# A change to a kernel

A Trainium2 kernel in raw Bass. Each change is traced through the code before it is run; then its result is given, and at the end why.

## The inputs

From the reference program:

~~~python
D_MODEL = 1024
BATCH = 1
SEQ = 512
DEPTH = 2
CHUNK = 64
EPS = 1e-6
ATT_HEAD_DIM = 64
ATT_Q_HEADS = 8
ATT_KV_HEADS = 2
ATT_GROUP = ATT_Q_HEADS // ATT_KV_HEADS
WINDOW = 128
SGU_BLOCK = 128
SGU_GROUPS = 8
SGU_GROUP_DIM = 64
SGU_WIDTH = SGU_GROUPS * SGU_GROUP_DIM
Q_W = ATT_Q_HEADS * ATT_HEAD_DIM
KV_W = ATT_KV_HEADS * ATT_HEAD_DIM
IN_W = Q_W + 2 * KV_W + 2 * SGU_WIDTH
MIX_W = Q_W + SGU_WIDTH
D_FF = 4 * D_MODEL
kernel_name = "hybrid_swa_sink_alibi_gmlp_block"
_drawn_inputs = setup_inputs
def setup_inputs(seed: int = 0) -> dict:
    key = jax.random.key(seed)
    ks = jax.random.split(key, 12)
    f32 = jnp.float32
    x = jax.random.normal(ks[0], (BATCH, SEQ, D_MODEL), f32)
    norm_mix = 1.0 + 0.05 * jax.random.normal(ks[1], (DEPTH, D_MODEL), f32)
    w_in = jax.random.normal(ks[2], (DEPTH, D_MODEL, IN_W), f32) * D_MODEL ** -0.5
    sinks = 0.5 * jax.random.normal(ks[3], (DEPTH, ATT_Q_HEADS), f32)
    w_s = jax.random.normal(ks[4], (DEPTH, SGU_GROUPS, SGU_BLOCK, SGU_BLOCK), f32) * SGU_BLOCK ** -0.5
    b_s = 1.0 + 0.1 * jax.random.normal(ks[5], (DEPTH, SGU_GROUPS, SGU_BLOCK), f32)
    w_o = jax.random.normal(ks[6], (DEPTH, MIX_W, D_MODEL), f32) * MIX_W ** -0.5
    norm_ffn = 1.0 + 0.05 * jax.random.normal(ks[7], (DEPTH, D_MODEL), f32)
    w_up = jax.random.normal(ks[8], (DEPTH, D_MODEL, D_FF), f32) * D_MODEL ** -0.5
    w_down = jax.random.normal(ks[9], (DEPTH, D_FF, D_MODEL), f32) * D_FF ** -0.5
    norm_final = 1.0 + 0.05 * jax.random.normal(ks[10], (D_MODEL,), f32)
    return {"x": x, "norm_mix": norm_mix, "w_in": w_in, "sinks": sinks,
            "w_s": w_s, "b_s": b_s, "w_o": w_o, "norm_ffn": norm_ffn,
            "w_up": w_up, "w_down": w_down, "norm_final": norm_final}
def setup_inputs(seed=0):
    import zlib
    import numpy as np
    out = dict(_drawn_inputs(seed))
    spreads = {}
    factors = {'sinks': 6.901}
    for name, (base, spread) in spreads.items():
        noise = np.random.default_rng([zlib.crc32(name.encode()), seed]).standard_normal(out[name].shape)
        drawn = base * np.exp(spread * noise) if base else spread * noise
        out[name] = __import__('jax').numpy.asarray(drawn.astype(out[name].dtype))
    for name, factor in factors.items():
        out[name] = (out[name] * factor).astype(out[name].dtype)
    return out
~~~

## The kernel

This version passes the check below. Parts that the changes do not touch are left out, as marked.

~~~python
from contextlib import ExitStack
import concourse.bass as bass
from concourse import mybir
F32 = mybir.dt.float32
F32R = mybir.dt.float32r
ALU = mybir.AluOpType
ACT = mybir.ActivationFunctionType
AX = mybir.AxisListType
P = 128
DEPTH = 2
SEQ = 512
D = 1024
KC = D // P
CHUNK = 64
NCH = SEQ // CHUNK
HD = 64
HQ = 8
NTOK = SEQ // P
GROUPS = 8
FF = 4 * D
QUARTERS = FF // D
EPS = 1e-6
GELU_C = 0.7978845608028654
GELU_A = 0.044715
LOWEST = -3.4028234663852886e38
GV_POS, K_POS, Q_POS, V_POS, U_POS, WO_POS, MLP_POS = 0, 4, 5, 9, 10, 14, 22
PER_QUARTER = 2 * KC
PER_LAYER = MLP_POS + QUARTERS * PER_QUARTER
SLOTS = 4
BANKS = 4
CREDIT = 4
OUT_BY_DVE = 5
WARM = 4
BY_POOL = 3
def slot_of(pos):
    return (pos - MLP_POS) % SLOTS
SLOT_USES = [sum(slot_of(i) == s for i in range(PER_LAYER)) for s in range(SLOTS)]
def landed_value(layer, pos):
    s = slot_of(pos)
    before = sum(slot_of(i) == s for i in range(pos))
    return (layer * SLOT_USES[s] + before + 1) * 16
def mlp_landed_value(layer, quad, s):
    before = sum(slot_of(i) == s for i in range(MLP_POS))
    return (layer * SLOT_USES[s] + before + quad + 1) * 16
def before_in_slot(pos):
    s = slot_of(pos)
    back = [i for i in range(pos) if slot_of(i) == s]
    return back[-1] if back else max(i for i in range(PER_LAYER) if slot_of(i) == s) - PER_LAYER
FM_PER_LAYER = PER_LAYER - K_POS
def fm_of(pos):
    return pos - K_POS
def bank_of(fm):
    return (fm + 2) % BANKS
def before_in_bank(fm):
    if fm >= BANKS:
        return fm - BANKS
    return max(j for j in range(FM_PER_LAYER) if bank_of(j) == bank_of(fm)) - FM_PER_LAYER
C_ORDER = (0, 2, 1, 3)
def build(nc, x, gains, weights, sinks, ws, bs, alibi, ident_in, out):
    with ExitStack() as ctx:
        def sb(name, shape, dt=F32):
            return ctx.enter_context(nc.sbuf_tensor(name, shape, dt))
        def sem(name):
            return ctx.enter_context(nc.semaphore(name))
# ... lines 65 to 67 left out
        xt = sb("xt", [P, KC, SEQ])
        xhi = sb("xhi", [P, KC, SEQ], F32R)
        xlo = sb("xlo", [P, KC, SEQ], F32R)
        ahi = sb("ahi", [P, KC, SEQ], F32R)
        alo = sb("alo", [P, KC, SEQ], F32R)
        sumsq = sb("sumsq", [P, SEQ])
        sq = sb("sq", [P, 2, SEQ])
        rbc = sb("rbc", [P, SEQ])
        diag = sb("diag", [P, NTOK, P])
        rcol = sb("rcol", [P, NTOK])
# ... lines 78 to 89 left out
        ut = sb("ut", [P, 4, SEQ])
# ... lines 91 to 102 left out
        ident = sb("ident", [P, P])
        ones = sb("ones", [P, P])
        eps = sb("eps", [P, 2])
        root = sb("root", [P, 1])
        zero = sb("zero", [P, 1])
        bank = [ctx.enter_context(nc.psum_tensor(f"bank{i}", [P, 512], F32)) for i in range(8)]
# ... lines 109 to 119 left out
        diag_ready = sem("diag_ready")
        r_filled = sem("r_filled")
        rbc_ready = sem("rbc_ready")
        whi_by_pool = sem("whi_by_pool")
        wlo_ready = sem("wlo_ready")
# ... lines 125 to 127 left out
        xlo_ready = sem("xlo_ready")
# ... lines 129 to 170 left out
        out_ready = sem("out_ready")
        out_by_pool = sem("out_by_pool")
        scaled_ready = sem("scaled_ready")
        out_stored = sem("out_stored")
        def sgu_bank(pr):
            return 4 + (pr + 2) % 4
        def mixbuf(pr):
            return (vt if pr % 2 else kt)[:, CHUNK:]
        def group_value(layer, pos):
            return layer * PER_LAYER + (pos + 1 + CREDIT)
        def evicted_value(layer, fm):
            return layer * FM_PER_LAYER + (fm + 1 + CREDIT)
        def final(m):
            return band[:, m // 2, (m % 2) * 4:(m % 2) * 4 + 4, :].rearrange("p n k -> p (n k)")
        block = ctx.enter_context(nc.Block())
        @block.sync
        def _(sp):
            def load(layer, pos, group):
                sp.wait_ge(wlo_ready, group_value(layer, before_in_slot(pos)))
                sp.dma_start(raw[:, slot_of(pos), :], weights[bass.ds(group, 1)].rearrange("a p f -> (a p) f")) \
                    .then_inc(raw_landed[slot_of(pos)], 16)
            with sp.Fori(0, DEPTH) as l:
# ... lines 193 to 203 left out
                with sp.Fori(0, QUARTERS * PER_QUARTER // SLOTS) as quad:
                    for s in range(SLOTS):
                        sp.wait_ge(wlo_ready, l * PER_LAYER + quad * SLOTS + (MLP_POS + s - SLOTS + 1 + CREDIT))
                        group = l * PER_LAYER + quad * SLOTS + (MLP_POS + s)
                        sp.dma_start(raw[:, s, :], weights[bass.ds(group, 1)].rearrange("a p f -> (a p) f")) \
                            .then_inc(raw_landed[s], 16)
            for m in range(OUT_BY_DVE):
                sp.wait_ge(out_ready, m + 1)
                sp.dma_start(out[m], final(m)).then_inc(out_stored, 16)
            sp.wait_ge(out_stored, 16 * KC)
        @block.gpsimd
        def _(pool):
            pool.memset(zero[:, :], 0.0).then_inc(zero_set, 1)
            pool.memset(eps[:, 0:1], EPS)
            pool.memset(eps[:, 1:2], 4 * EPS).then_inc(wlo_ready, CREDIT)
            for m in range(2, KC, 2):
                pool.dma_start(xt[:, m:m + 2, :], x[m:m + 2].rearrange("m p t -> p m t")).then_inc(x_landed[m // 2], 16)
            pool.wait_ge(zero_set, 1)
            def low(slot, cols, ready):
                pool.tensor_tensor(wlo[:, slot, cols], raw[:, slot, cols], whi[:, slot, cols], ALU.subtract) \
                    .then_inc(ready, 1)
            with pool.Fori(0, DEPTH) as l:
                for pos in range(MLP_POS):
                    s = slot_of(pos)
                    if pos < BY_POOL:
# ... lines 229 to 231 left out
                        for h in range(parts):
                            cols = slice(h * (D // parts), (h + 1) * (D // parts))
                            pool.tensor_tensor(whi[:, s, cols], raw[:, s, cols],
                                               zero[:, :].broadcast_to([P, D // parts]), ALU.add) \
                                .then_inc(whi_by_pool, 1)
                            pool.wait_ge(whi_by_pool, l * (BY_POOL + 1) + (pos + 1 + (h if pos == 0 else 1)))
                            if h < parts - 1:
                                low(s, cols, half_ready)
# ... lines 240 to 243 left out
                with pool.Fori(0, QUARTERS * PER_QUARTER // SLOTS) as quad:
                    for s in range(SLOTS):
                        pool.wait_ge(whi_ready, l * (PER_LAYER - BY_POOL) + quad * SLOTS + (MLP_POS + s - BY_POOL + 1))
                        low(s, slice(0, D), wlo_ready)
            pool.wait_ge(rbc_ready, 2 * DEPTH + 1)
            for m in range(OUT_BY_DVE, KC):
                pool.wait_ge(scaled_ready, m - OUT_BY_DVE + 1)
                pool.tensor_tensor(final(m), gv[:, m - OUT_BY_DVE, :], rbc[:, :], ALU.mult).then_inc(out_by_pool, 1)
        @block.tensor
        def _(pe):
            def products(pos, lay, q, hi, lo, before_chunk=None, order=range(KC)):
                s = slot_of(pos)
                o = bank[bank_of(fm_of(pos))][:, :]
                pe.wait_ge(wlo_ready, lay * PER_LAYER + q * PER_QUARTER + (pos + 1 + CREDIT))
                for kc in order:
                    if before_chunk:
                        before_chunk(kc)
                    wc = slice(kc * P, (kc + 1) * P)
                    pe.matmul(o, wlo[:, s, wc], hi[:, kc, :], start=(kc == order[0]), stop=False)
                    pe.matmul(o, whi[:, s, wc], hi[:, kc, :], start=False, stop=False)
                    mm = pe.matmul(o, whi[:, s, wc], lo[:, kc, :], start=False, stop=(kc == order[-1]))
                mm.then_inc(group_done, 1)
            def statistics(norm, columns):
                pe.wait_ge(sumsq_steps, norm * (KC - 1) + (KC - 1))
                for t in range(NTOK):
                    mm = pe.matmul(columns[:, t:t + 1], sumsq[:, t * P:(t + 1) * P], ones[:, 0:1],
                                   start=True, stop=True)
                mm.then_inc(stat_filled, 1)
            def spread(norm, row):
                pe.wait_ge(diag_ready, norm + 1)
                for t in range(NTOK):
                    mm = pe.matmul(row[:, t * P:(t + 1) * P], ones[:, :], diag[:, t, :], start=True, stop=True)
                mm.then_inc(r_filled, 1)
            def bank_free(lay, fm):
                pe.wait_ge(evicted, evicted_value(lay, before_in_bank(fm)))
            pe.wait_ge(ones_set, 2)
            pe.wait_ge(diag_zeroed, 1)
            for i in range(WARM):
                pe.matmul(bank[7][:, :], ones[:, :], diag[:, :, :].rearrange("p t k -> p (t k)"),
                          start=True, stop=True)
            with pe.Fori(0, DEPTH) as l:
                for s4 in range(4):
                    pos = GV_POS + s4
                    s = slot_of(pos)
                    steps = [(t, b) for b in range(2) for t in range(NTOK)]
                    if s4 == 3:
                        steps.sort()
                    for t, b in steps:
# ... lines 292 to 295 left out
                        elif t == 0 and (s4 == 0 or b == 0):
                            pe.wait_ge(wlo_ready, group_value(l, pos))
                        if t == 0:
                            pe.wait_ge(xlo_ready, l * (2 * KC) + (kc + 1))
                        o = bank[4 + t][:, :]
                        pe.matmul(o, xhi[:, kc, tok], wlo[:, s, wc], start=(kc == 0), stop=False)
                        pe.matmul(o, xhi[:, kc, tok], whi[:, s, wc], start=False, stop=False)
                        mm = pe.matmul(o, xlo[:, kc, tok], whi[:, s, wc], start=False, stop=(kc == KC - 1))
                        if s4 == 3 and b == 1 and t < NTOK - 1:
                            mm.then_inc(gv_done, 1)
                    mm.then_inc(group_done, 1)
                bank_free(l, 3)
                statistics(2 * l, bank[1])
                def project(pos):
                    fm = fm_of(pos)
                    if fm in (2, 3):
                        pe.wait_ge(rbc_ready, 2 * l + 1)
                    else:
                        bank_free(l, fm)
                    products(pos, l, 0, xhi, xlo)
                def scores(ci):
                    c = C_ORDER[ci]
                    half, tp = c // 2, c % 2
                    part = slice(half * HD, (half + 1) * HD)
                    pe.wait_ge(evicted, evicted_value(l, fm_of(Q_POS) + 2 * tp + 1))
                    for nh in range(2):
                        f = 2 * ci + nh
                        if f < 4:
                            pe.wait_ge(square_ready, l * 8 + (f + 1))
                        else:
                            pe.wait_ge(scores_taken, l * 8 + (f - 4 + 1))
                        for n in range(4 * nh, 4 * nh + 4):
                            mm = pe.matmul(bank[4 + f % 4][:, (n % 4) * P:(n % 4 + 1) * P],
                                           qt[part, n, 2 * tp:2 * tp + 2, :].rearrange("p t q -> p (t q)"),
                                           kt[part, n * CHUNK:n * CHUNK + P], start=True, stop=True)
                        mm.then_inc(scores_filled, 1)
                def turn_probs(ci):
                    c = C_ORDER[ci]
                    pe.wait_ge(probs_ready, l * 4 + (ci + 1))
                    for nh in range(2):
                        f = 2 * ci + nh
                        if ci == 0:
                            pe.wait_ge(scores_taken, l * 8 + (6 + nh + 1))
                        elif ci == 1:
                            pe.wait_ge(vband_taken, l * 2 + (nh + 1))
                        else:
                            pe.wait_ge(sgu_taken, l * 4 + (f - 4 + 1))
                        for n in range(4 * nh, 4 * nh + 4):
                            mm = pe.transpose(bank[4 + (f + 2) % 4][:, (n % 4) * P:(n % 4 + 1) * P],
                                              band[:, c, n, :], ident[:, :])
                        mm.then_inc(pt_filled, 1)
# ... lines 347 to 360 left out
                for nh in range(2):
# ... lines 362 to 365 left out
                    mm.then_inc(vband_filled, 1)
                project(U_POS + 1)
                turn_probs(0)
                turn_probs(1)
                project(U_POS + 2)
                def mix_positions(pr):
                    pe.wait_ge(pt_taken, l * 8 + (pr + 1))
                    for t in range(NTOK):
                        for r in range(2):
                            g = 2 * pr + r
                            mm = pe.matmul(bank[sgu_bank(pr)][r * HD:(r + 1) * HD, t * P:(t + 1) * P],
                                           gv[:, t, g * HD:(g + 1) * HD], wst[:, g, :], start=True, stop=True)
                    mm.then_inc(sgu_filled, 1)
                pe.wait_ge(gate_landed, l * 64 + 64)
                pe.wait_ge(zeros_set, 1)
                pe.wait_ge(vn_ready, l * 4 + 4)
                mix_positions(0)
                mix_positions(1)
                project(U_POS + 3)
                mix_positions(2)
                mix_positions(3)
                turn_probs(2)
                turn_probs(3)
                pe.wait_ge(pt_taken, l * 8 + 8)
                for b in range(4):
                    for n in range(2 * b, 2 * b + 2):
                        for half in range(2):
                            part = slice(half * HD, (half + 1) * HD)
                            mm = pe.matmul(bank[4 + b][part, (n % 2) * 256:(n % 2 + 1) * 256],
                                           vband[:, n, part], band[:, 2 * half:2 * half + 2, n, :],
                                           start=True, stop=True)
                    mm.then_inc(pv_filled, 1)
                def mixed(kc):
                    if kc == 0:
                        pe.wait_ge(att_lo, l * 4 + 4)
                    if kc >= 4:
                        pe.wait_ge(sgu_lo, l * 4 + (kc - 4 + 1))
                for m in range(KC):
                    pos = WO_POS + m
                    bank_free(l, fm_of(pos))
                    products(pos, l, 0, ahi, alo, mixed if m == 0 else None, order=(4, 5, 6, 7, 0, 1, 2, 3))
                def mlp_group(q, pos, hi, lo, before_chunk=None):
                    pe.wait_ge(evicted, l * FM_PER_LAYER + q * PER_QUARTER + (fm_of(pos) - BANKS + 1 + CREDIT))
                    products(pos, l, q, hi, lo, before_chunk)
                def rest_of_quarter(q):
                    for m in range(1, KC):
                        mlp_group(q, MLP_POS + m, xhi, xlo)
                    for m in range(KC):
                        mlp_group(q, MLP_POS + KC + m, ahi, alo,
                                  (lambda kc: pe.wait_ge(hid_lo, l * (QUARTERS * KC) + q * KC + (kc + 1)))
                                  if m == 0 else None)
                mlp_group(0, MLP_POS, xhi, xlo, lambda kc: pe.wait_ge(xlo_ready, l * (2 * KC) + (KC + kc + 1)))
                statistics(2 * l + 1, bank[4])
                spread(2 * l + 1, bank[5])
                with pe.Fori(0, QUARTERS - 1) as q:
                    rest_of_quarter(q)
                    mlp_group(q, MLP_POS + PER_QUARTER, xhi, xlo)
                rest_of_quarter(QUARTERS - 1)
            statistics(2 * DEPTH, bank[4])
            spread(2 * DEPTH, bank[5])
        @block.scalar
        def _(act):
            def high(l, pos, q=0):
                s = slot_of(pos)
                if pos < MLP_POS:
                    act.wait_ge(raw_landed[s], landed_value(l, pos))
                    act.wait_ge(group_done, group_value(l, before_in_slot(pos)))
                else:
                    k = pos - MLP_POS
                    act.wait_ge(raw_landed[s], l * (16 * SLOT_USES[s]) + q * (16 * PER_QUARTER // SLOTS)
                                + mlp_landed_value(0, k // SLOTS, s))
                    act.wait_ge(group_done, l * PER_LAYER + q * PER_QUARTER
                                + (pos - SLOTS + 1 + CREDIT))
                act.activation(whi[:, s, :], raw[:, s, :], ACT.Copy).then_inc(whi_ready, 1)
            def norm_chunk(norm, m, gain_col):
                act.mul(xhi[:, m, :], xt[:, m, :], gain_col).then_inc(xhi_ready, 1)
                dst = sumsq[:, :] if m == 0 else sq[:, m % 2, :]
                if m >= 3:
                    act.wait_ge(sumsq_steps, norm * (KC - 1) + (m - 2))
                act.activation(dst, xt[:, m, :], ACT.Square).then_inc(sq_ready, 1)
            def std(norm, columns):
                act.activation(root[:, :], eps[:, 0:1], ACT.Sqrt)
                act.wait_ge(stat_filled, norm + 1)
                act.activation(rcol[:, :], columns[:, 0:NTOK], ACT.Sqrt, scale=1.0 / D, bias=eps[:, 0:1]) \
                    .then_inc(std_ready, 1)
            def take_spread(norm, row):
                act.wait_ge(r_filled, norm + 1)
                act.copy(rbc[:, :], row[:, :]).then_inc(rbc_ready, 1)
            act.dma_start(gain[:, :], gains).then_inc(gain_landed, 16)
            act.dma_start(xt[:, 0:2, :], x[0:2].rearrange("m p t -> p m t")).then_inc(x_landed[0], 16)
            act.wait_ge(gain_landed, 16)
            act.wait_ge(wlo_ready, CREDIT)
            for m in range(KC):
                act.wait_ge(x_landed[m // 2], 16)
                norm_chunk(0, m, gain[:, m:m + 1])
            act.dma_start(ident[:, :], ident_in).then_inc(const_landed, 16)
            act.dma_start(bias[:, :, :, :].rearrange("p c a k -> p (c a k)"), alibi).then_inc(const_landed, 16)
            for r in range(2):
                src = sinks[:, r].rearrange("(a l) c -> a (l c)", a=1).broadcast_to([HD, DEPTH * 4])
                act.dma_start(sink[r * HD:(r + 1) * HD, :], src).then_inc(const_landed, 16)
            with act.Fori(0, DEPTH) as l:
                def softmax(ci):
                    c = C_ORDER[ci]
                    act.wait_ge(negmax_ready, l * 4 + (ci + 1))
                    for n in range(NCH):
                        act.activation(band[:, c, n, :], band[:, c, n, :], ACT.Exp, bias=negmax[:, c, n:n + 1],
                                       accum_out=den[:, c, n:n + 1])
                    act.wait_ge(sinkarg_ready, l * 4 + (ci + 1))
                    act.activation(sinkexp[:, c, :], sinkarg[:, c, :], ACT.Exp).then_inc(exps_done, 1)
                def square_gate(t):
                    if t < NTOK - 1:
                        act.wait_ge(gv_done, l * 3 + (t + 1))
                    else:
                        act.wait_ge(group_done, group_value(l, GV_POS + 3))
                    if t >= 2:
                        act.wait_ge(gelu_ready, l * 8 + (t - 1))
                    act.mul(z[:, t % 2, :], bank[4 + t][:, :], rcol[:, t:t + 1])
                    act.activation(pp[:, t % 2, :], bank[4 + t][:, :], ACT.Square, scale=rcol[:, t:t + 1]) \
                        .then_inc(square_ready, 1)
                def tanh(k):
                    act.wait_ge(poly_ready, l * 8 + (k + 1))
                    act.activation(pp[:, k % 2, :], pp[:, k % 2, :], ACT.Tanh, scale=GELU_C * GELU_A) \
                        .then_inc(tanh_ready, 1)
                def centred_square(t):
                    act.wait_ge(centred, l * 4 + (t + 1))
                    if t >= 2:
                        act.wait_ge(gvar_ready, l * 4 + (t - 1))
                    act.activation(sq[:, t % 2, :], gv[:, t, :], ACT.Square).then_inc(csq_ready, 1)
                def take_turned(ci):
                    c = C_ORDER[ci]
                    for f in range(2 * ci, 2 * ci + 2):
                        act.wait_ge(pt_filled, l * 8 + (f + 1))
                        act.copy(band[:, c, 4 * (f % 2):4 * (f % 2) + 4, :],
                                 bank[4 + (f + 2) % 4][:, :].rearrange("p (n k) -> p n k", n=4)).then_inc(pt_taken, 1)
                def product_high(pr):
                    act.wait_ge(sgu_ready, l * 4 + (pr + 1))
                    act.copy(ahi[:, 4 + pr, :], sq[:, pr % 2, :]).then_inc(sgu_hi, 1)
                def gelu_u(c):
                    act.wait_ge(evicted, evicted_value(l, fm_of(U_POS) + c))
                    act.wait_ge(gelu_ready, l * 8 + (c + 3))
                    act.activation(pp[:, c % 2, :], z[:, c % 2, :], ACT.Square).then_inc(square_ready, 1)
                    tanh(4 + c)
                for pos in range(3, 7):
                    high(l, pos)
                std(2 * l, bank[1])
                high(l, 7)
                act.wait_ge(rcol_ready, 2 * l + 1)
                square_gate(0)
                square_gate(1)
                tanh(0)
                take_spread(2 * l, bank[0])
                high(l, 8)
                square_gate(2)
                tanh(1)
                centred_square(0)
                high(l, 9)
                square_gate(3)
                tanh(2)
# ... lines 524 to 536 left out
                softmax(2)
                high(l, 14)
                for nh in range(2):
                    act.wait_ge(vband_filled, l * 2 + (nh + 1))
                    act.copy(vband[:, 4 * nh:4 * nh + 4, :],
                             bank[4 + nh][:, :].rearrange("p (n k) -> p n k", n=4)).then_inc(vband_taken, 1)
                gelu_u(0)
                softmax(3)
                high(l, 15)
                gelu_u(1)
                take_turned(0)
                take_turned(1)
                high(l, 16)
                gelu_u(2)
                for pr in range(2):
                    product_high(pr)
                high(l, 17)
                gelu_u(3)
                take_turned(2)
                take_turned(3)
                for pr in range(2, 4):
                    product_high(pr)
                for b in range(4):
                    act.wait_ge(pv_filled, l * 4 + (b + 1))
                    act.copy(ahi[:, 0:4, b * P:(b + 1) * P].rearrange("p t (n q) -> p t n q", n=2),
                             bank[4 + b][:, :].rearrange("p (n t q) -> p t n q", n=2, t=4)).then_inc(att_hi, 1)
                for m in range(KC):
                    act.wait_ge(evicted, evicted_value(l, fm_of(WO_POS + m)))
                    norm_chunk(2 * l + 1, m, gain[:, bass.ds(l * (2 * KC) + (KC + m), 1)])
                    high(l, WO_POS + m + 4)
                def hidden_high(q, m):
                    act.wait_ge(hid_ready, l * (QUARTERS * KC) + q * KC + (m + 1))
                    act.copy(ahi[:, m % KC, :], pp[:, m % 2, :]).then_inc(hid_hi, 1)
                    high(l, MLP_POS + m + 4, q)
                def rest_of_quarter(q, last):
                    for m in range(1, KC):
                        hidden_high(q, m)
                    for m in range(KC):
                        if last:
                            act.wait_ge(evicted, l * FM_PER_LAYER + q * PER_QUARTER
                                        + (fm_of(MLP_POS + KC + m) + 1 + CREDIT))
                            norm_chunk(2 * l + 2, m, gain[:, bass.ds(l * (2 * KC) + (2 * KC + m), 1)])
                        if not last or m < KC - 4:
                            high(l, MLP_POS + KC + m + 4, q)
                def next_first(q):
                    act.wait_ge(hid_ready, l * (QUARTERS * KC) + q * KC + (KC + 1))
                    act.copy(ahi[:, 0, :], pp[:, 0, :]).then_inc(hid_hi, 1)
                    high(l, MLP_POS + PER_QUARTER + 4, q)
                std(2 * l + 1, bank[4])
# ... lines 586 to 591 left out
            for m in range(OUT_BY_DVE, KC):
                g = gain[:, 2 * DEPTH * KC + m:2 * DEPTH * KC + m + 1]
                act.mul(gv[:, m - OUT_BY_DVE, :], xt[:, m, :], g).then_inc(scaled_ready, 1)
            std(2 * DEPTH, bank[4])
            take_spread(2 * DEPTH, bank[5])
            for m in range(OUT_BY_DVE, KC):
                act.wait_ge(out_by_pool, m - OUT_BY_DVE + 1)
                act.dma_start(out[m], final(m)).then_inc(out_stored, 16)
        @block.vector
        def _(dve):
            def norm_low(norm, m, gain_col):
                dve.wait_ge(xhi_ready, norm * KC + (m + 1))
                dve.scalar_tensor_tensor(xlo[:, m, :], xt[:, m, :], gain_col, xhi[:, m, :],
                                         ALU.mult, ALU.subtract).then_inc(xlo_ready, 1)
            def add_square(norm, m):
                if m >= 1:
                    dve.wait_ge(sq_ready, norm * KC + (m + 1))
                    if m >= 2:
                        dve.wait_ge(sumsq_steps, norm * (KC - 1) + (m - 1))
                    dve.tensor_tensor(sumsq[:, :], sumsq[:, :], sq[:, m % 2, :], ALU.add).then_inc(sumsq_steps, 1)
            def rms(norm):
                dve.wait_ge(std_ready, norm + 1)
                dve.reciprocal(rcol[:, :], rcol[:, :]).then_inc(rcol_ready, 1)
                dve.wait_ge(rcol_ready, norm + 1)
                dve.tensor_tensor(diag[:, :, :], ident[:, :].rearrange("p (a k) -> p a k", a=1).broadcast_to([P, NTOK, P]),
                                  rcol[:, :].rearrange("p (t a) -> p t a", a=1).broadcast_to([P, NTOK, P]),
                                  ALU.mult).then_inc(diag_ready, 1)
            dve.memset(wst[P // 2:P, :, 0:P // 2], 0.0).then_inc(zeros_set, 1)
            dve.memset(diag[:, :, :], 0.0).then_inc(diag_zeroed, 1)
            dve.memset(ones[:, :], 1.0).then_inc(ones_set, 1)
            dve.memset(kt[:, 0:CHUNK], 0.0).then_inc(ones_set, 1)
            dve.memset(vt[:, 0:CHUNK], 0.0).then_inc(group_done, CREDIT)
            dve.memset(sinkarg[:, :, :], 0.0).then_inc(evicted, CREDIT)
            dve.wait_ge(gain_landed, 16)
            for m in range(KC):
                dve.wait_ge(x_landed[m // 2], 16)
                norm_low(0, m, gain[:, m:m + 1])
                add_square(0, m)
            dve.wait_ge(const_landed, 16 * 4)
            with dve.Fori(0, DEPTH) as l:
                def scaled(pos, dst):
                    by_chunk = lambda ap: ap.rearrange("p (n q) -> p n q", n=NCH)
                    dve.wait_ge(group_done, group_value(l, pos))
                    dve.tensor_tensor(dst, by_chunk(bank[bank_of(fm_of(pos))][:, :]), by_chunk(rbc[:, :]),
                                      ALU.mult).then_inc(evicted, 1)
                def scores(ci):
                    c = C_ORDER[ci]
                    for f in range(2 * ci, 2 * ci + 2):
                        dve.wait_ge(scores_filled, l * 8 + (f + 1))
                        src = bank[4 + f % 4]
                        first = 1 if f % 2 == 0 else 0
                        if first:
                            dve.scalar_tensor_tensor(band[:, c, 0, :], src[:, 0:P], HD ** -0.5, bias[:, c, 1, :],
                                                     ALU.mult, ALU.add)
                        n0 = 4 * (f % 2)
                        dve.scalar_tensor_tensor(
                            band[:, c, n0 + first:n0 + 4, :],
                            src[:, first * P:].rearrange("p (n k) -> p n k", k=P), HD ** -0.5,
                            bias[:, c, 0:1, :].broadcast_to([P, 4 - first, P]), ALU.mult, ALU.add) \
                            .then_inc(scores_taken, 1)
                    dve.wait_ge(scores_taken, l * 8 + (2 * ci + 2))
                    dve.tensor_reduce(rowmax[:, c, :], band[:, c, :, :], AX.X, ALU.max).then_inc(rowmax_ready, 1)
                    dve.wait_ge(rowmax_ready, l * 4 + (ci + 1))
                    s_col = sink_now[:, c:c + 1]
                    dve.tensor_scalar(negmax[:, c, :], rowmax[:, c, :], s_col, -1.0, ALU.max, ALU.mult) \
                        .then_inc(negmax_ready, 1)
                    dve.wait_ge(negmax_ready, l * 4 + (ci + 1))
                    dve.tensor_scalar(sinkarg[:, c, :], negmax[:, c, :], s_col, None, ALU.add).then_inc(sinkarg_ready, 1)
                def normalise(ci):
                    c = C_ORDER[ci]
                    dve.wait_ge(exps_done, l * 4 + (ci + 1))
                    dve.tensor_tensor(dsum[:, c, :], den[:, c, :], sinkexp[:, c, :], ALU.add).then_inc(dsum_ready, 1)
                    dve.wait_ge(dsum_ready, l * 4 + (ci + 1))
                    dve.reciprocal(rden[:, c, :], dsum[:, c, :]).then_inc(rden_ready, 1)
                    dve.wait_ge(rden_ready, l * 4 + (ci + 1))
                    dve.tensor_tensor(band[:, c, :, :], band[:, c, :, :],
                                      rden[:, c, :].rearrange("p (n a) -> p n a", a=1).broadcast_to([P, NCH, P]),
                                      ALU.mult).then_inc(probs_ready, 1)
                def poly(k):
                    dve.wait_ge(square_ready, l * 8 + (k + 1))
                    dve.scalar_tensor_tensor(pp[:, k % 2, :], pp[:, k % 2, :], 1.0 / GELU_A, z[:, k % 2, :],
                                             ALU.add, ALU.mult).then_inc(poly_ready, 1)
                def gate(k, dst):
                    dve.wait_ge(tanh_ready, l * 8 + (k + 1))
                    dve.scalar_tensor_tensor(dst, pp[:, k % 2, :], 1.0, z[:, k % 2, :],
                                             ALU.add, ALU.mult).then_inc(gelu_ready, 1)
                def by_group(ap):
                    return ap.rearrange("p (g c) -> p g c", g=GROUPS)
                def centre(t):
                    dve.wait_ge(gelu_ready, l * 8 + (t + 1))
                    dve.tensor_reduce(gsum[:, t, :], by_group(gv[:, t, :]), AX.X, ALU.add).then_inc(gsum_ready, 1)
                    dve.wait_ge(gsum_ready, l * 4 + (t + 1))
                    dve.scalar_tensor_tensor(
                        by_group(gv[:, t, :]), gsum[:, t, :].rearrange("p (g a) -> p g a", a=1).broadcast_to([P, GROUPS, HD]),
                        -1.0 / HD, by_group(gv[:, t, :]), ALU.mult, ALU.add).then_inc(centred, 1)
                def variance(t):
                    dve.wait_ge(csq_ready, l * 4 + (t + 1))
                    dve.tensor_reduce(gvar[:, t, :], by_group(sq[:, t % 2, :]), AX.X, ALU.add).then_inc(gvar_ready, 1)
                def normed_gates():
                    dve.wait_ge(gstd_ready, l + 1)
                    dve.reciprocal(grstd[:, :, :], grstd[:, :, :]).then_inc(grstd_ready, 1)
                    dve.wait_ge(grstd_ready, l + 1)
                    for t in range(NTOK):
                        dve.tensor_tensor(by_group(gv[:, t, :]), by_group(gv[:, t, :]),
                                          grstd[:, t, :].rearrange("p (g a) -> p g a", a=1).broadcast_to([P, GROUPS, HD]),
                                          ALU.mult).then_inc(vn_ready, 1)
                def take(ap):
                    return ap.rearrange("p (n q) -> p n q", n=NCH)
                dve.tensor_copy(sink_now[:, :], sink[:, bass.ds(l * 4, 4)]).then_inc(sink_taken, 1)
# ... lines 701 to 705 left out
                centre(0)
                dve.wait_ge(rbc_ready, 2 * l + 1)
                scaled(K_POS, take(kt[:, CHUNK:]))
                poly(2)
# ... lines 710 to 742 left out
                gate(6, ut[:, 2, :])
                def sgu_low(pr):
                    dve.wait_ge(sgu_hi, l * 4 + (pr + 1))
                    dve.tensor_tensor(alo[:, 4 + pr, :], sq[:, pr % 2, :], ahi[:, 4 + pr, :], ALU.subtract) \
                        .then_inc(sgu_lo, 1)
                def mixed(pr):
                    dve.wait_ge(sgu_filled, l * 4 + (pr + 1))
                    dve.tensor_tensor(mixbuf(pr).rearrange("p (t i) -> p t i", t=NTOK),
                                      bank[sgu_bank(pr)][:, :].rearrange("p (t i) -> p t i", t=NTOK),
                                      bsb[:, pr:pr + 1, :].broadcast_to([P, NTOK, P]), ALU.add).then_inc(sgu_taken, 1)
                def product(pr):
                    dve.wait_ge(gelu_ready, l * 8 + (4 + pr + 1))
                    dve.wait_ge(sgu_taken, l * 4 + (pr + 1))
                    dve.scalar_tensor_tensor(sq[:, pr % 2, :], mixbuf(pr), 0.5, ut[:, pr, :],
                                             ALU.mult, ALU.mult).then_inc(sgu_ready, 1)
                mixed(0)
                mixed(1)
                product(0)
                product(1)
                sgu_low(0)
                sgu_low(1)
                scaled(U_POS + 3, take(z[:, 1, :]))
                poly(7)
                mixed(2)
                mixed(3)
                gate(7, ut[:, 3, :])
                product(2)
                product(3)
                sgu_low(2)
                sgu_low(3)
                for b in range(4):
                    dve.wait_ge(att_hi, l * 4 + (b + 1))
                    a = slice(b * P, (b + 1) * P)
                    dve.tensor_tensor(alo[:, 0:4, a].rearrange("p t (n q) -> p t n q", n=2),
                                      bank[4 + b][:, :].rearrange("p (n t q) -> p t n q", n=2, t=4),
                                      ahi[:, 0:4, a].rearrange("p t (n q) -> p t n q", n=2),
                                      ALU.subtract).then_inc(att_lo, 1)
                def residual(q, pos, m):
                    dve.wait_ge(group_done, l * PER_LAYER + q * PER_QUARTER + (pos + 1 + CREDIT))
                    dve.tensor_tensor(xt[:, m, :], bank[bank_of(fm_of(pos))][:, :], xt[:, m, :], ALU.add) \
                        .then_inc(evicted, 1)
                def ffn_low(m):
                    norm_low(2 * l + 1, m, gain[:, bass.ds(l * (2 * KC) + (KC + m), 1)])
                def next_norm(m):
                    add_square(2 * l + 2, m)
                    norm_low(2 * l + 2, m, gain[:, bass.ds(l * (2 * KC) + (2 * KC + m), 1)])
                for m in range(KC):
                    residual(0, WO_POS + m, m)
                    if m >= 1:
                        ffn_low(m - 1)
# ... lines 793 to 797 left out
                def hidden_low(q, m):
                    dve.wait_ge(hid_hi, l * (QUARTERS * KC) + q * KC + (m + 1))
                    dve.tensor_tensor(alo[:, m % KC, :], pp[:, m % 2, :], ahi[:, m % KC, :], ALU.subtract) \
                        .then_inc(hid_lo, 1)
                def hidden(q, m, low_before=None):
                    pos = MLP_POS + m if m < KC else MLP_POS + PER_QUARTER
                    dve.wait_ge(group_done, l * PER_LAYER + q * PER_QUARTER + (pos + 1 + CREDIT))
                    dve.tensor_tensor(z[:, m % 2, :], bank[bank_of(fm_of(pos))][:, :], rbc[:, :], ALU.mult) \
                        .then_inc(evicted, 1)
                    if low_before is not None:
                        hidden_low(q, low_before)
                    dve.wait_ge(evicted, l * FM_PER_LAYER + q * PER_QUARTER + (fm_of(pos) + 1 + CREDIT))
                    dve.scalar_tensor_tensor(pp[:, m % 2, :], z[:, m % 2, :], 0.0, z[:, m % 2, :],
                                             ALU.max, ALU.mult).then_inc(hid_ready, 1)
                def rest_of_quarter(q, last):
                    for m in range(1, KC):
                        hidden(q, m, m - 1)
                    hidden_low(q, KC - 1)
                    for m in range(KC):
                        residual(q, MLP_POS + KC + m, m)
                        if last and m >= 1:
                            next_norm(m - 1)
                    if last:
                        next_norm(KC - 1)
                rms(2 * l + 1)
                dve.wait_ge(rbc_ready, 2 * l + 2)
                hidden(0, 0)
                with dve.Fori(0, QUARTERS - 1) as q:
                    rest_of_quarter(q, False)
                    hidden(q, KC)
                rest_of_quarter(QUARTERS - 1, True)
            rms(2 * DEPTH)
            dve.wait_ge(rbc_ready, 2 * DEPTH + 1)
            for m in range(OUT_BY_DVE):
                g = gain[:, 2 * DEPTH * KC + m:2 * DEPTH * KC + m + 1]
                dve.scalar_tensor_tensor(final(m), xt[:, m, :], g, rbc[:, :], ALU.mult, ALU.mult).then_inc(out_ready, 1)
def kernel(**inputs):
    import numpy as np
    import concourse.bacc as bacc
    from concourse.bass_utils import run_bass_kernel_spmd as run
    a = {k: np.asarray(v) for k, v in inputs.items()}
    L = DEPTH
    qw, kvw, sw = HQ * HD, 2 * HD, GROUPS * HD
    rows = lambda w: w.reshape(L, KC, P, -1)
    tiles = lambda w: rows(w).reshape(L, KC, P, -1, P).transpose(0, 3, 2, 1, 4).reshape(L, -1, P, D)
    w_in = a["w_in"]
    q_cols = w_in[:, :, :qw].reshape(L, D, 2, 4, HD).transpose(0, 1, 3, 2, 4).reshape(L, D, qw)
    at = [qw, qw + kvw, qw + 2 * kvw, qw + 2 * kvw + sw, qw + 2 * kvw + 2 * sw]
    k_cols, v_cols, u_cols, gv_cols = (w_in[:, :, s:e] for s, e in zip(at, at[1:]))
    gv_part = rows(gv_cols).reshape(L, 4, 2, P, sw).transpose(0, 1, 3, 2, 4).reshape(L, 4, P, D)
    w_o = a["w_o"]
    att_rows = w_o[:, :qw].reshape(L, 2, 4, HD, D).transpose(0, 2, 1, 3, 4).reshape(L, qw, D)
    wo = np.concatenate([att_rows, w_o[:, qw:]], axis=1)
    up = tiles(a["w_up"]).reshape(L, QUARTERS, KC, P, D)
    down = a["w_down"].reshape(L, QUARTERS, KC, P, KC, P).transpose(0, 1, 4, 3, 2, 5).reshape(L, QUARTERS, KC, P, D)
    mlp = np.concatenate([up, down], axis=2).reshape(L, -1, P, D)
    stream = np.concatenate([gv_part, tiles(k_cols), tiles(q_cols), tiles(v_cols), tiles(u_cols), tiles(wo), mlp],
                            axis=1).reshape(L * PER_LAYER, P, D)
    norms = np.stack([a["norm_mix"][0], a["norm_ffn"][0], a["norm_mix"][1], a["norm_ffn"][1], a["norm_final"]])
    dist = np.abs(np.arange(CHUNK)[:, None] + CHUNK - np.arange(P)[None, :])
    alibi = np.zeros((2, CHUNK, 4, 2, P), np.float32)
    for c in range(4):
        for r in range(2):
            head = 4 * (c // 2) + 2 * (c % 2) + r
            alibi[r, :, c, 0] = alibi[r, :, c, 1] = -(2.0 ** (-8.0 * (head + 1) / HQ)) * dist
    alibi[:, :, :, 1, :CHUNK] = LOWEST
    arrays = {
        "x_in": a["x"][0].T.reshape(KC, P, SEQ),
        "gains_in": norms.reshape(5, KC, P).transpose(2, 0, 1).reshape(P, 5 * KC),
        "weights_in": stream,
        "sinks_in": a["sinks"].reshape(L, 4, 2).transpose(2, 0, 1),
        "ws_in": a["w_s"].transpose(0, 3, 1, 2),
        "bs_in": a["b_s"].reshape(L, 4, 2, P).transpose(2, 0, 1, 3),
        "alibi_in": alibi.reshape(P, 8 * P),
        "ident_in": np.eye(P, dtype=np.float32),
    }
    arrays = {k: np.ascontiguousarray(v) for k, v in arrays.items()}
    nc = bacc.Bacc("TRN2", target_bir_lowering=False, num_devices=1)
    ap = {k: nc.dram_tensor(k, v.shape, mybir.dt.from_np(v.dtype), kind="ExternalInput").ap()
          for k, v in arrays.items()}
    out = nc.dram_tensor("out_t", (KC, P, SEQ), F32, kind="ExternalOutput").ap()
    build(nc, ap["x_in"], ap["gains_in"], ap["weights_in"], ap["sinks_in"].rearrange("r l c -> l r c"), ap["ws_in"],
          ap["bs_in"].rearrange("r l c i -> l r c i"), ap["alibi_in"], ap["ident_in"], out)
    r = run(nc, [arrays], core_ids=[0])
    return np.ascontiguousarray(r.results[0]["out_t"].reshape(D, SEQ).T).reshape(1, SEQ, D)
~~~

## The check

Each version is built for the chip and then run in the instruction-level simulator with its race detector on. The run must end, and the outputs must be finite and agree with the reference within bounds. A version can fail by a data race, a semaphore race, a deadlock, NaN or inf, wrong values, a read of memory that it has not written, or a refusal by the build. The simulator fills memory that was never written with NaN and refuses most reads of bytes that still belong to an earlier tile.

## Change 1, to the kernel above

~~~diff
--- before.py
+++ after.py
@@ -270,8 +270,8 @@
                                    start=True, stop=True)
                 mm.then_inc(stat_filled, 1)
             def spread(norm, row):
-                pe.wait_ge(diag_ready, norm + 1)
                 for t in range(NTOK):
+                    pe.wait_ge(diag_ready, norm * NTOK + (t + 1))
                     mm = pe.matmul(row[:, t * P:(t + 1) * P], ones[:, :], diag[:, t, :], start=True, stop=True)
                 mm.then_inc(r_filled, 1)
             def bank_free(lay, fm):
@@ -306,13 +306,13 @@
                     mm.then_inc(group_done, 1)
                 bank_free(l, 3)
                 statistics(2 * l, bank[1])
-                def project(pos):
+                def project(pos, before_chunk=None):
                     fm = fm_of(pos)
                     if fm in (2, 3):
                         pe.wait_ge(rbc_ready, 2 * l + 1)
                     else:
                         bank_free(l, fm)
-                    products(pos, l, 0, xhi, xlo)
+                    products(pos, l, 0, xhi, xlo, before_chunk)
                 def scores(ci):
                     c = C_ORDER[ci]
                     half, tp = c // 2, c % 2
@@ -379,13 +379,14 @@
                 pe.wait_ge(gate_landed, l * 64 + 64)
                 pe.wait_ge(zeros_set, 1)
                 pe.wait_ge(vn_ready, l * 4 + 4)
-                mix_positions(0)
-                mix_positions(1)
-                project(U_POS + 3)
-                mix_positions(2)
-                mix_positions(3)
-                turn_probs(2)
-                turn_probs(3)
+                for pr in range(4):
+                    mix_positions(pr)
+                def turn_others(kc):
+                    if kc == 2:
+                        turn_probs(2)
+                    if kc == 5:
+                        turn_probs(3)
+                project(U_POS + 3, turn_others)
                 pe.wait_ge(pt_taken, l * 8 + 8)
                 for b in range(4):
                     for n in range(2 * b, 2 * b + 2):
@@ -403,7 +404,7 @@
                 for m in range(KC):
                     pos = WO_POS + m
                     bank_free(l, fm_of(pos))
-                    products(pos, l, 0, ahi, alo, mixed if m == 0 else None, order=(4, 5, 6, 7, 0, 1, 2, 3))
+                    products(pos, l, 0, ahi, alo, mixed if m == 0 else None, order=(4, 5, 6, 0, 1, 2, 3, 7))
                 def mlp_group(q, pos, hi, lo, before_chunk=None):
                     pe.wait_ge(evicted, l * FM_PER_LAYER + q * PER_QUARTER + (fm_of(pos) - BANKS + 1 + CREDIT))
                     products(pos, l, q, hi, lo, before_chunk)
@@ -414,8 +415,11 @@
                         mlp_group(q, MLP_POS + KC + m, ahi, alo,
                                   (lambda kc: pe.wait_ge(hid_lo, l * (QUARTERS * KC) + q * KC + (kc + 1)))
                                   if m == 0 else None)
-                mlp_group(0, MLP_POS, xhi, xlo, lambda kc: pe.wait_ge(xlo_ready, l * (2 * KC) + (KC + kc + 1)))
-                statistics(2 * l + 1, bank[4])
+                def first_up(kc):
+                    pe.wait_ge(xlo_ready, l * (2 * KC) + (KC + kc + 1))
+                    if kc == KC - 1:
+                        statistics(2 * l + 1, bank[4])
+                mlp_group(0, MLP_POS, xhi, xlo, first_up)
                 spread(2 * l + 1, bank[5])
                 with pe.Fori(0, QUARTERS - 1) as q:
                     rest_of_quarter(q)
@@ -453,8 +457,9 @@
                 act.copy(rbc[:, :], row[:, :]).then_inc(rbc_ready, 1)
             act.dma_start(gain[:, :], gains).then_inc(gain_landed, 16)
             act.dma_start(xt[:, 0:2, :], x[0:2].rearrange("m p t -> p m t")).then_inc(x_landed[0], 16)
+            act.wait_ge(wlo_ready, CREDIT)
+            act.activation(root[:, :], eps[:, 0:1], ACT.Square)
             act.wait_ge(gain_landed, 16)
-            act.wait_ge(wlo_ready, CREDIT)
             for m in range(KC):
                 act.wait_ge(x_landed[m // 2], 16)
                 norm_chunk(0, m, gain[:, m:m + 1])
@@ -500,10 +505,12 @@
                 def product_high(pr):
                     act.wait_ge(sgu_ready, l * 4 + (pr + 1))
                     act.copy(ahi[:, 4 + pr, :], sq[:, pr % 2, :]).then_inc(sgu_hi, 1)
-                def gelu_u(c):
+                def gelu_square(c):
                     act.wait_ge(evicted, evicted_value(l, fm_of(U_POS) + c))
                     act.wait_ge(gelu_ready, l * 8 + (c + 3))
                     act.activation(pp[:, c % 2, :], z[:, c % 2, :], ACT.Square).then_inc(square_ready, 1)
+                def gelu_u(c):
+                    gelu_square(c)
                     tanh(4 + c)
                 for pos in range(3, 7):
                     high(l, pos)
@@ -548,18 +555,23 @@
                 take_turned(1)
                 high(l, 16)
                 gelu_u(2)
-                for pr in range(2):
-                    product_high(pr)
-                high(l, 17)
-                gelu_u(3)
+                product_high(0)
+                product_high(1)
                 take_turned(2)
+                product_high(2)
                 take_turned(3)
-                for pr in range(2, 4):
-                    product_high(pr)
-                for b in range(4):
+                def attended_high(b):
                     act.wait_ge(pv_filled, l * 4 + (b + 1))
                     act.copy(ahi[:, 0:4, b * P:(b + 1) * P].rearrange("p t (n q) -> p t n q", n=2),
                              bank[4 + b][:, :].rearrange("p (n t q) -> p t n q", n=2, t=4)).then_inc(att_hi, 1)
+                gelu_square(3)
+                attended_high(0)
+                tanh(7)
+                attended_high(1)
+                attended_high(2)
+                attended_high(3)
+                product_high(3)
+                high(l, 17)
                 for m in range(KC):
                     act.wait_ge(evicted, evicted_value(l, fm_of(WO_POS + m)))
                     norm_chunk(2 * l + 1, m, gain[:, bass.ds(l * (2 * KC) + (KC + m), 1)])
@@ -613,9 +625,9 @@
                 dve.wait_ge(std_ready, norm + 1)
                 dve.reciprocal(rcol[:, :], rcol[:, :]).then_inc(rcol_ready, 1)
                 dve.wait_ge(rcol_ready, norm + 1)
-                dve.tensor_tensor(diag[:, :, :], ident[:, :].rearrange("p (a k) -> p a k", a=1).broadcast_to([P, NTOK, P]),
-                                  rcol[:, :].rearrange("p (t a) -> p t a", a=1).broadcast_to([P, NTOK, P]),
-                                  ALU.mult).then_inc(diag_ready, 1)
+                for t in range(NTOK):
+                    dve.tensor_scalar(diag[:, t, :], ident[:, :], rcol[:, t:t + 1], None, ALU.mult) \
+                        .then_inc(diag_ready, 1)
             dve.memset(wst[P // 2:P, :, 0:P // 2], 0.0).then_inc(zeros_set, 1)
             dve.memset(diag[:, :, :], 0.0).then_inc(diag_zeroed, 1)
             dve.memset(ones[:, :], 1.0).then_inc(ones_set, 1)
@@ -755,28 +767,32 @@
                     dve.wait_ge(sgu_taken, l * 4 + (pr + 1))
                     dve.scalar_tensor_tensor(sq[:, pr % 2, :], mixbuf(pr), 0.5, ut[:, pr, :],
                                              ALU.mult, ALU.mult).then_inc(sgu_ready, 1)
-                mixed(0)
-                mixed(1)
-                product(0)
-                product(1)
-                sgu_low(0)
-                sgu_low(1)
-                scaled(U_POS + 3, take(z[:, 1, :]))
-                poly(7)
-                mixed(2)
-                mixed(3)
-                gate(7, ut[:, 3, :])
-                product(2)
-                product(3)
-                sgu_low(2)
-                sgu_low(3)
-                for b in range(4):
+                def attended_low(b):
                     dve.wait_ge(att_hi, l * 4 + (b + 1))
                     a = slice(b * P, (b + 1) * P)
                     dve.tensor_tensor(alo[:, 0:4, a].rearrange("p t (n q) -> p t n q", n=2),
                                       bank[4 + b][:, :].rearrange("p (n t q) -> p t n q", n=2, t=4),
                                       ahi[:, 0:4, a].rearrange("p t (n q) -> p t n q", n=2),
                                       ALU.subtract).then_inc(att_lo, 1)
+                mixed(0)
+                mixed(1)
+                product(0)
+                product(1)
+                sgu_low(0)
+                mixed(2)
+                sgu_low(1)
+                mixed(3)
+                product(2)
+                sgu_low(2)
+                scaled(U_POS + 3, take(z[:, 1, :]))
+                poly(7)
+                attended_low(0)
+                gate(7, ut[:, 3, :])
+                attended_low(1)
+                product(3)
+                attended_low(2)
+                attended_low(3)
+                sgu_low(3)
                 def residual(q, pos, m):
                     dve.wait_ge(group_done, l * PER_LAYER + q * PER_QUARTER + (pos + 1 + CREDIT))
                     dve.tensor_tensor(xt[:, m, :], bank[bank_of(fm_of(pos))][:, :], xt[:, m, :], ALU.add) \
@@ -827,10 +843,10 @@
                     hidden(q, KC)
                 rest_of_quarter(QUARTERS - 1, True)
             rms(2 * DEPTH)
-            dve.wait_ge(rbc_ready, 2 * DEPTH + 1)
+            dve.wait_ge(r_filled, 2 * DEPTH + 1)
             for m in range(OUT_BY_DVE):
                 g = gain[:, 2 * DEPTH * KC + m:2 * DEPTH * KC + m + 1]
-                dve.scalar_tensor_tensor(final(m), xt[:, m, :], g, rbc[:, :], ALU.mult, ALU.mult).then_inc(out_ready, 1)
+                dve.scalar_tensor_tensor(final(m), xt[:, m, :], g, bank[5][:, :], ALU.mult, ALU.mult).then_inc(out_ready, 1)
 def kernel(**inputs):
     import numpy as np
     import concourse.bacc as bacc
~~~

### Trace

1. Hunks in order.
- `spread`: waits on `diag_ready` per block, at `norm * NTOK + (t + 1)`.
- `project`: passes `before_chunk` through.
- PE: four `mix_positions` first, then U_POS+3 with `turn_probs(2)` and `turn_probs(3)` at kc 2 and 5.
- Output projection: order becomes 4,5,6,0,1,2,3,7.
- First up group: `statistics` into bank 4 before chunk 7.
- ACT start: a Square of `eps` into `root`, and two waits swapped.
- `gelu_u` is split; the ACT tail is reordered and `high(l, 17)` moves last.
- `rms`: four `tensor_scalar` writes of `diag`, four increments.
- DVE tail is reordered around `sq`, `kt`/`vt`, `alo` and banks 4 to 7.
- Final DVE output: waits on `r_filled` and reads `bank[5]` instead of `rbc`.

2. Does `diag_ready` count right? Each `rms` now adds 4. Norm 0 waits 1..4, norm 1 waits 5..8 and norm 4 waits 17..20. Each block has its own increment. `rcol` is guarded by `dve.wait_ge(rcol_ready, norm + 1)`. The operands `ident` and `rcol[:, t:t + 1]` are fp32 SBUF, a legal pointer scalar. Rewriting `diag` for norm n+1 requires `std_ready`, hence `stat_filled` from a PE group issued after the earlier spread. Matmuls complete in program order, so that reuse is ordered.

3. Do the early `mix_positions` overwrite live banks? `sgu_bank` gives 6, 7, 4, 5 for pr 0..3. `turn_probs(0)` and `turn_probs(1)` used f=0..3, also banks 6, 7, 4, 5. Each mix waits `pt_taken >= l*8 + pr + 1`, so the copy that emptied that bank is done. `turn_probs(2)` has f=4,5, banks 6 and 7, and waits `sgu_taken` 1 and 2; `turn_probs(3)` has banks 4 and 5 and waits 3 and 4. Each matches the `mixed(pr)` read of the same bank.

4. Do transposes inside the U_POS+3 group clear its partial sum? Position 13 has fm 9 and bank (9+2)%4 = 3. The transposes use banks 4 to 7, and the has_written bits are cleared per bank, so bank 3 keeps its sum. `bank_free(l, 9)` waits for fm 5, the last user of bank 3.

5. Is there a cycle in the tail? PE cannot finish position 13 until `sgu_taken` 4 and `probs_ready` 4. DVE reaches `mixed(3)` after `sgu_low(0)` and `sgu_low(1)`, which need `sgu_hi` 1 and 2. ACT gives these after `gelu_u(2)`, whose partner is `gate(6)`, ahead of `mixed(0)`. The `normalise` calls lie in omitted lines; none is printed after `gate(6)`, so they are not moved by the diff. ACT's `take_turned(2)` needs `pt_filled` 6, then `product_high(2)` needs `sgu_ready` 3 from DVE `product(2)`. That needs no later ACT work: `gelu_ready` 7 and `sgu_taken` 3 are met. `take_turned(3)` then follows `turn_probs(3)`, and group 13 ends.

6. Continuing: DVE `scaled(U_POS + 3)` gives `evicted`; ACT `gelu_square(3)` gives `square_ready` 8; DVE `poly(7)` gives `poly_ready` 8. ACT `attended_high(0)` needs `pv_filled` 1, which PE gives after `pt_taken` 8. DVE `attended_low(0)` follows `att_hi` 1, then ACT `tanh(7)` releases `gate(7)`. ACT goes on to `att_hi` 4; DVE does `product(3)`, `sgu_ready` 4; ACT `product_high(3)` gives `sgu_hi` 4; DVE `sgu_low(3)` ends the chain. No wait points backward.

7. Could `high(l, 17)` placed last starve PE? Position 17 is slot 3 after position 13. PE needs it at output m=3. Its m=0 needs `sgu_lo` 4, which comes from `product_high(3)`, ahead of `high(l, 17)` on ACT. The order closes.

8. Buffer reuse on DVE: `mixed(2)` rewrites `kt` after `product(0)` read it, and `mixed(3)` rewrites `vt` after `product(1)`. `product(2)` rewrites `sq[:, 0]` after `sgu_low(0)`, which waited `sgu_hi` 1, so ACT's read is finished too. `product(3)` rewrites `sq[:, 1]` after `sgu_low(1)`. `gelu_square(3)` rewrites `pp[:, 1]` under `gelu_ready` l*8+6, after `gate(5)`.

9. Output order: start is at kc 4 and stop at kc 7. Waits are `sgu_lo` 1, 2, 3, then `att_lo` 4, then `sgu_lo` 4, each before its chunk.

10. `statistics` inside the first up group: that group has fm 18, bank 0; the statistics go to bank 4. Bank 4's last DVE read, `attended_low(0)`, is behind PE's `att_lo` wait. `sumsq_steps` comes from residuals and squares that need the output groups, not this one; the exact DVE lines are left out. ACT start: `eps` is read after `wlo_ready` CREDIT, the same guard under which `std` reads it; `root` is reused only by ACT.

11. Final hunk. DVE: `dve.wait_ge(r_filled, 2 * DEPTH + 1)`, value 5, then five `scalar_tensor_tensor` reads of `bank[5][:, :]`. ACT: `take_spread(2 * DEPTH, bank[5])` does `act.wait_ge(r_filled, norm + 1)`, also 5, then `act.copy(rbc[:, :], row[:, :])` from bank 5. Is the operand legal and written? One PSUM input is allowed, and all four blocks are filled before `r_filled`. The values equal those of `rbc`.

12. Does anything separate the two readers? The removed wait was `rbc_ready` 5, which placed DVE after ACT's copy. Nothing replaces it: ACT waits on no DVE semaphore there, and DVE waits on none of ACT's after `r_filled`. Both start on the same increment, over all 128 partitions and 512 columns. The Trainium skill's PSUM page states that ScalarE and VectorE touching one bank and quadrant together raise `PSUM_COLLISION`, read against read included, with wrong data for the readers. Elsewhere `attended_low(b)` waits `att_hi` before sharing ACT's bank, so this pair is the unguarded one.

13. Weighing: the reordered tail, the counts and the interleaved groups close. The remaining fault is the unordered ACT and DVE access to bank 5, met by construction at the last norm. Both accesses are reads, so a detector that ignores read pairs would let the run finish with right values; that is the main doubt. The forecast is a PSUM bank conflict.

Verdict before the run: it fails with a data race (chance of passing: 42 in 100).

### Result

The version failed with a data race.

~~~text
PsumBankConflict: PSUM bank conflict (core 0): Activation READ(bank5) and the earlier DVE READ(bank5) both use PSUM bank 5, partitions 0-31, and nothing orders them: the earlier instruction is DVE instruction #575 and engine Activation is only synchronized with DVE instructions through #570.
Prior Instruction I-4286 : DVE TensorScalarPtr out=[dt.float32@band_set+2048:[[4096, 128], [1, 512]]] in=[dt.float32@xt_set+2048:[[4096, 128], [1, 512]], dt.float32@gain_set+36:[[40, 128], [1, 1]], dt.float32@bank5_set:[[512, 128], [1, 512]]] op0=AluOpType.mult reverse0=False op1=AluOpType.mult reverse1=False apply_transpose=False is_tensor_scalar_addr=False is_scalar_tensor_tensor=True is_tensor_tensor_scan=False negate_second_output=False  update:S[out_ready]++1
Current Instruction I-3394 : ACT TensorCopy wait:S[r_filled]>=5 out=[dt.float32@rbc_set:[[512, 128], [1, 512]]] in=[dt.float32@bank5_set:[[512, 128], [1, 512]]]  update:S[rbc_ready]++1
~~~

## Trying a fix

Step 12 found it: DVE #575 reads `bank5` while Activation, synchronized with DVE only through #570, copies it on `r_filled` >= 5. The readers need an order or separate banks; a second spread into bank 6 keeps DVE independent of the copy.

~~~diff
--- before.py
+++ after.py
@@ -428,4 +428,5 @@
             statistics(2 * DEPTH, bank[4])
             spread(2 * DEPTH, bank[5])
+            spread(2 * DEPTH, bank[6])
         @block.scalar
         def _(act):
@@ -844,8 +845,8 @@
                 rest_of_quarter(QUARTERS - 1, True)
             rms(2 * DEPTH)
-            dve.wait_ge(r_filled, 2 * DEPTH + 1)
+            dve.wait_ge(r_filled, 2 * DEPTH + 2)
             for m in range(OUT_BY_DVE):
                 g = gain[:, 2 * DEPTH * KC + m:2 * DEPTH * KC + m + 1]
-                dve.scalar_tensor_tensor(final(m), xt[:, m, :], g, bank[5][:, :], ALU.mult, ALU.mult).then_inc(out_ready, 1)
+                dve.scalar_tensor_tensor(final(m), xt[:, m, :], g, bank[6][:, :], ALU.mult, ALU.mult).then_inc(out_ready, 1)
 def kernel(**inputs):
     import numpy as np
~~~

ACT reads bank 5 and DVE reads bank 6, so the pair no longer meets. The sixth `r_filled` increment follows the fifth on PE, so ACT's wait for 5 stays sound. Bank 6 was last read by the attended copies, behind PE's `att_lo` wait, and `diag` is not rewritten. The risk left is a wrong value or an ordering fault that the early stop hid; a pass is likely. Chance of passing: 90 in 100.

The patched version passed the check.

The pass confirms that ACT on bank 5 and DVE on bank 6 no longer conflict, and that the sixth `r_filled` increment does no harm; the patched version was not run on a chip. The patch cures the fault and keeps DVE independent of ACT's copy. It costs four extra matmuls into a second bank and makes DVE wait for them. Making DVE wait for `rbc_ready` 5 would be another place to mend.

## Why change 1 failed

The rule comes from the message and from the Trainium skill's PSUM page: two engines on one bank and quadrant need an order, even when both only read. Before the change, `dve.wait_ge(rbc_ready, 2 * DEPTH + 1)` and the operand `rbc[:, :]` kept DVE behind ACT's copy and off the bank. A chip would be exposed too: both reads start from one increment, and the page reports mostly wrong data for such readers. This kernel on a chip: not run.

The trace in hindsight. The forecast was right. Steps 11 and 12 decided it, and both hold. The result settles the doubt of step 13: the detector does count read against read as a conflict. The patched version keeps the reordered tail, the split `diag` writes and the moved `statistics`, so the closings of steps 2 to 10 agree with its pass in the simulator. Step 5 (the place of the `normalise` calls) and step 10 (the last `sumsq_steps` increments) rested partly on left-out lines.

To carry over. When a change lets a second engine read a PSUM bank directly instead of its SBUF copy, check that a semaphore orders it against the engine that makes the copy, or give it a bank of its own, unless the two reads use different quadrants; a shared wait on the producer gives no order between the two readers.
